# A change to a kernel

A Trainium2 kernel in Tile for eight cores. Each change is traced through the code before it is run; then its result is given, and at the end why.

## The inputs

From the reference program:

~~~python
D_MODEL = 2048
BATCH = 1
SEQ = 512
DEPTH = 1
D_MIX = D_MODEL
D_ATTN = D_MIX // 2
D_CONV = D_MIX - D_ATTN
ATTN_HEAD_DIM = 64
ATTN_VALUE_DIM = 2 * ATTN_HEAD_DIM
N_ATTN_HEADS = D_ATTN // ATTN_VALUE_DIM
QK_COLS = N_ATTN_HEADS * 2 * ATTN_HEAD_DIM
V_COLS = N_ATTN_HEADS * ATTN_VALUE_DIM
GLU_COLS = 2 * D_CONV
D_IN_PROJ = 2 * QK_COLS + V_COLS + GLU_COLS
CONV_WIDTH = 31
QUERY_BLOCK = 128
REL_BUCKETS = 32
REL_MAX_EXACT = REL_BUCKETS // 2
REL_MAX_DISTANCE = 128
PEER_HEADS = 8
PEER_N_KEYS = 128
PEER_N_EXPERTS = PEER_N_KEYS * PEER_N_KEYS
PEER_KEY_DIM = 256
PEER_HALF_DIM = PEER_KEY_DIM // 2
PEER_TOPK = 16
PEER_TOKEN_BLOCK = 128
LN_EPS = 1e-5
DEEPNORM_ALPHA = (2.0 * DEPTH) ** 0.25
DEEPNORM_BETA = (8.0 * DEPTH) ** -0.25
kernel_name = "hybrid_diffattn_conformer_peer_deepnorm"
_drawn_inputs = setup_float32
def setup_float32(seed: int = 0) -> dict:
    key = jax.random.key(0)
    ks = jax.random.split(key, 24)
    f32 = jnp.float32
    nrm = lambda k, shape: jax.random.normal(k, shape, f32)
    L = DEPTH
    return {
        "x": nrm(ks[0], (BATCH, SEQ, D_MODEL)),
        "w_in": nrm(ks[1], (L, D_MODEL, D_IN_PROJ)) * D_MODEL ** -0.5,
        "b_glu": 0.02 * nrm(ks[2], (L, GLU_COLS)),
        "conv_w": nrm(ks[3], (L, CONV_WIDTH, D_CONV)) * CONV_WIDTH ** -0.5,
        "conv_b": 0.02 * nrm(ks[4], (L, D_CONV)),
        "conv_ln_g": 1.0 + 0.02 * nrm(ks[5], (L, D_CONV)),
        "conv_ln_b": 0.02 * nrm(ks[6], (L, D_CONV)),
        "lambda_q1": 0.1 * nrm(ks[7], (L, ATTN_HEAD_DIM)),
        "lambda_k1": 0.1 * nrm(ks[8], (L, ATTN_HEAD_DIM)),
        "lambda_q2": 0.1 * nrm(ks[9], (L, ATTN_HEAD_DIM)),
        "lambda_k2": 0.1 * nrm(ks[10], (L, ATTN_HEAD_DIM)),
        "subln_g": 1.0 + 0.02 * nrm(ks[11], (L, ATTN_VALUE_DIM)),
        "rel_bias": 0.1 * nrm(ks[12], (REL_BUCKETS, N_ATTN_HEADS)),
        "w_out": nrm(ks[13], (L, D_MIX, D_MODEL)) * (D_MIX ** -0.5) * DEEPNORM_BETA,
        "ln1_g": 1.0 + 0.02 * nrm(ks[14], (L, D_MODEL)),
        "ln1_b": 0.02 * nrm(ks[15], (L, D_MODEL)),
        "peer_wq": nrm(ks[16], (L, D_MODEL, PEER_HEADS * PEER_KEY_DIM)) * D_MODEL ** -0.5,
        "peer_keys": nrm(ks[17], (L, PEER_HEADS, 2, PEER_N_KEYS, PEER_HALF_DIM)) * PEER_HALF_DIM ** -0.5,
        "peer_u": nrm(ks[18], (L, PEER_N_EXPERTS, D_MODEL)) * D_MODEL ** -0.5,
        "peer_v": nrm(ks[19], (L, PEER_N_EXPERTS, D_MODEL)) * DEEPNORM_BETA,
        "ln2_g": 1.0 + 0.02 * nrm(ks[20], (L, D_MODEL)),
        "ln2_b": 0.02 * nrm(ks[21], (L, D_MODEL)),
    }
def setup_float32(seed=0):
    import zlib
    import numpy as np
    out = dict(_drawn_inputs(seed))
    spreads = {}
    factors = {'b_glu': 2.91,
     'conv_ln_g': 2.832,
     'conv_ln_b': 3.117,
     'lambda_q2': 3.453,
     'lambda_k2': 5.172,
     'ln2_g': 8.247,
     'ln2_b': 7.945,
     'lambda_q1': 3.561,
     'lambda_k1': 4.627,
     'subln_g': 2.932}
    for name, (base, spread) in spreads.items():
        noise = np.random.default_rng([zlib.crc32(name.encode()), seed]).standard_normal(out[name].shape)
        drawn = base * np.exp(spread * noise) if base else spread * noise
        out[name] = __import__('jax').numpy.asarray(drawn.astype(out[name].dtype))
    for name, factor in factors.items():
        out[name] = (out[name] * factor).astype(out[name].dtype)
    return out
def setup_inputs():
    return {k: jnp.asarray(v).astype(jnp.bfloat16) for k, v in setup_float32(0).items()}
~~~

## The kernel

This version passes the check below.

~~~python
import math
import numpy as np
from concourse import mybir
import concourse.bass as bass
from concourse.kernels.custom_comms.mesh import tile_mesh_allgather_device, tile_mesh_alltoall_device
C8 = ("core_a", "core_b", "hbm")
BF = mybir.dt.bfloat16
HF = mybir.dt.float16
F32 = mybir.dt.float32
U32 = mybir.dt.uint32
ALU = mybir.AluOpType
ACT = mybir.ActivationFunctionType
AX = mybir.AxisListType
ALPHA = 2.0 ** 0.25
EPS = 1e-5
NEG = -1e30
G8 = [list(range(8))]
N_PE_T = 3
MB = mybir.EngineType
def input_shard_spec():
    return {
        "conv_w": (None, None, C8),
        "conv_b": (None, C8),
        "conv_ln_g": (None, C8),
        "conv_ln_b": (None, C8),
        "rel_bias": (None, C8),
        "w_out": (None, None, C8),
        "peer_wq": (None, None, C8),
        "peer_keys": (None, C8, None, None, None),
        "peer_u": (None, C8, None),
        "peer_v": (None, C8, None),
    }
def _bucket_onehot():
    j = np.arange(640)
    dist = 511 - j
    n = np.maximum(dist, 1).astype(np.float32)
    large = 16 + (np.log(n / 16) / math.log(8.0) * 16 + 1e-4).astype(np.int32)
    large = np.minimum(large, 31)
    b = np.where(dist < 16, np.maximum(dist, 0), large)
    oh = np.zeros((33, 640), np.float32)
    oh[b, j] = 1.0
    oh[:32, dist < 0] = 0.0
    oh[32, dist < 0] = 1.0
    return oh
def kernel(tc, ins, outs):
    nc = tc.nc
    out = outs[0]
    f16 = np.float16
    c_ident = nc.inline_tensor(np.eye(128).astype(f16), name="c_ident")
    c_blk = nc.inline_tensor((np.kron(np.eye(16), np.ones((8, 8))) / 2048.0).astype(np.float32), name="c_blk")
    c_iota = nc.inline_tensor(np.tile(np.arange(128).astype(f16), (128, 1)), name="c_iota")
    c_iota16 = nc.inline_tensor(np.tile(np.tile(np.repeat(np.arange(16), 16), 2).astype(f16), (128, 1)), name="c_iotas")
    c_oh = nc.inline_tensor(_bucket_onehot().astype(f16), name="c_oh")
    pid = nc.sync.partition_id()
    pida = nc.scalar.partition_id()
    V, S, PE, PL = nc.vector, nc.scalar, nc.tensor, nc.gpsimd
    with (
        tc.sbuf_pool(name="persist", bufs=1) as pp,
        tc.psum_pool(name="psum", bufs=1) as psp,
        tc.tile_pool(name="dram", bufs=1, space=bass.MemoryType.DRAM) as dp,
    ):
        NB = {"mm": 3, "tp": 2, "sm": 2, "g": 1}
        def bank(tag, shape=(128, 512), dt=F32):
            return psp.tile(list(shape), dt, name="b_" + tag, tag=tag, bufs=NB[tag])
        ut = [pp.tile([128, 16, 128], BF, name=f"ut{i}", tag=f"u{i}") for i in range(16)]
        x1T = pp.tile([128, 8, 2, 512], HF, name="x1T")
        wqs = pp.tile([128, 16, 256], BF, name="wqs")
        identb = pp.tile([128, 128], BF, name="identb")
        identh = pp.tile([128, 128], HF, name="identh")
        blk = pp.tile([128, 128], F32, name="blk")
        iota = pp.tile([128, 128], HF, name="iota")
        iotaX = pp.tile([128, 128, 16], HF, name="iotaX")
        iota16 = pp.tile([128, 2, 16, 16], HF, name="iota16")
        gb = pp.tile([128, 4, 256], BF, name="gb")
        cst = pp.tile([128, 8], F32, name="cst")
        keysT = pp.tile([128, 2, 128], BF, name="keysT")
        yn = pp.tile([128, 4, 256], HF, name="yn")
        V.memset(cst[:, 0:8], -0.5)
        with tc.sbuf_pool(name="ph1", bufs=1) as p1:
            xT = p1.tile([128, 16, 512], BF, name="xT")
            wsrc = ins["w_in"][0].rearrange("(k p) c -> p k c", p=128)
            offs = [4096, 3072, 0, 1024, 2048]
            w = [p1.tile([128, 16, 128], BF, name=f"w{i}", tag=f"w{i}") for i in range(5)]
            for lo, hi in ((0, 8), (8, 12), (12, 16)):
                nc.sync.dma_start_transpose(out=xT[:, lo:hi, :], in_=ins["x"][0, :, lo * 128:hi * 128])
            S.dma_start(out=identh[:], in_=c_ident[:, :])
            cwb = p1.tile([31, 128], BF, name="cwb")
            S.dma_start(out=cwb[:], in_=ins["conv_w"][0])
            vecs = p1.tile([128, 12], BF, name="vecs")
            vecf = p1.tile([128, 12], F32, name="vecf")
            def load_w(i, q, p):
                q.dma_start(out=w[i][:], in_=wsrc[:, :, bass.ds(p * 128 + offs[i], 128)])
            load_w(0, S, pida)
            load_w(1, S, pida)
            for i in range(2):
                S.dma_start(out=vecs[:, i:i + 1], in_=ins["b_glu"][0, bass.ds(pida * 128 + 1024 * i, 128)].unsqueeze(1))
            for i in range(2, 5):
                load_w(i, nc.sync, pid)
            cbz = p1.tile([128, 128], BF, name="cbz")
            PL.memset(cbz[:], 0.0)
            PL.dma_start(out=cbz[0:1, :], in_=ins["conv_b"][:, :])
            rbr = p1.tile([32, 1], BF, name="rbr")
            PL.dma_start(out=rbr[:], in_=ins["rel_bias"][:, :])
            oh = p1.tile([33, 640], HF, name="oh")
            PL.dma_start(out=oh[:], in_=c_oh[:, :])
            lamv = p1.tile([64, 4], BF, name="lamv")
            for i, nm in enumerate(("lambda_q1", "lambda_k1", "lambda_q2", "lambda_k2")):
                PL.dma_start(out=lamv[:, i:i + 1], in_=ins[nm][0].unsqueeze(1))
            for i, nm in enumerate(("conv_ln_g", "conv_ln_b", "subln_g")):
                PL.dma_start(out=vecs[:, 3 + i:4 + i], in_=ins[nm][0, 0:128].unsqueeze(1))
            onerow = p1.tile([128, 128], BF, name="onerow")
            ones = p1.tile([128, 128], F32, name="ones")
            hp = p1.tile([128, 544], HF, name="hp")
            q0 = p1.tile([128, 512], HF, name="q0")
            q1 = p1.tile([128, 512], HF, name="q1")
            wo = p1.tile([128, 16, 256], BF, name="wo")
            xo = p1.tile([128, 4, 256], BF, name="xo")
            kraw = p1.tile([128, 2, 128], BF, name="kraw")
            kT = p1.tile([128, 512], HF, name="kT")
            rbx = p1.tile([33, 128], BF, name="rbx")
            cb = p1.tile([128, 640], BF, name="cb")
            cbd = dp.tile([128 * 640], BF, name="cbd")
            TB = p1.tile([128, 512], BF, name="TB")
            diag = p1.tile([128, 31, 128], BF, name="diag", tag="diag")
            un = [p1.tile([128, 2048], BF, name=f"un{i}", tag=f"w{i}") for i in range(N_PE_T)]
            def load_un(i):
                nc.sync.dma_start(out=un[i][:], in_=ins["peer_u"][0, i * 128:(i + 1) * 128, :])
            def u_transpose(i):
                for hh in range(2):
                    ptu = bank("tp", (128, 8, 128), BF)
                    for k in range(8):
                        kk = hh * 8 + k
                        PE.transpose(ptu[:, k], un[i][:, kk * 128:(kk + 1) * 128], identb[:])
                    S.activation(ut[i][:, hh * 8:hh * 8 + 8], ptu[:], ACT.Copy)
            def rstd(dst, var, eps):
                PL.tensor_scalar(out=dst, in0=var, scalar1=eps, scalar2=None, op0=ALU.add)
                PL.tensor_tensor(out=dst, in0=dst, in1=cst[:, 0:dst.shape[1]], op=ALU.pow)
            with tc.manual_schedule(engines={MB.PE, MB.DVE, MB.Activation, MB.Pool, MB.SP}):
                V.memset(onerow[:], 0.0)
                V.memset(onerow[0:1, :], 1.0)
                V.memset(ones[:], 1.0)
                V.memset(hp[:, 0:30], 0.0)
                V.memset(rbx[32:33, :], NEG)
                PL.memset(q0[64:128, :], 0.0)
                PL.memset(q1[0:64, :], 0.0)
                V.tensor_copy(out=identb[:], in_=identh[:])
                pcw = bank("tp", (128, 32), BF)
                PE.transpose(pcw[:, 0:31], cwb[:], identb[0:31, 0:31])
                cwT = p1.tile([128, 31], F32, name="cwT")
                V.tensor_scalar(out=cwT[:], in0=pcw[:, 0:31], scalar1=0.5, scalar2=None, op0=ALU.mult)
                V.tensor_copy(out=rbx[0:32, :], in_=rbr[:].to_broadcast([32, 128]))
                for lo, n in ((0, 512), (512, 128)):
                    pb = bank("sm")
                    PE.matmul(pb[:, 0:n], rbx[:], oh[:, lo:lo + n], start=True, stop=True)
                    S.activation(cb[:, lo:lo + n], pb[:, 0:n], ACT.Copy)
                for j in range(31):
                    V.tensor_scalar(out=diag[:, j], in0=identb[:], scalar1=cwT[:, j:j + 1], scalar2=None, op0=ALU.mult)
                V.tensor_copy(out=vecf[:, 0:2], in_=vecs[:, 0:2])
                V.tensor_scalar(out=vecf[:, 1:2], in0=vecf[:, 1:2], scalar1=0.5, scalar2=None, op0=ALU.mult)
                V.tensor_copy(out=vecf[:, 3:6], in_=vecs[:, 3:6])
                V.tensor_scalar(out=vecf[:, 3:5], in0=vecf[:, 3:5], scalar1=0.5, scalar2=None, op0=ALU.mult)
                V.tensor_scalar(out=vecf[:, 5:6], in0=vecf[:, 5:6], scalar1=0.8, scalar2=None, op0=ALU.mult)
                prod = p1.tile([64, 2], F32, name="prod")
                lv = lamv[:].rearrange("p (a b) -> p a b", b=2)
                V.tensor_tensor(out=prod[:].unsqueeze(2), in0=lv[:, :, 0:1], in1=lv[:, :, 1:2], op=ALU.mult)
                nc.sync.dma_start(out=cbd[:].rearrange("(p f) -> p f", p=128), in_=cb[:])
                wov = ins["w_out"][0].rearrange("(k p) c -> p k c", p=128)
                nc.sync.dma_start(out=wo[:, 8:16], in_=wov[:, 8:16])
                nc.sync.dma_start(out=TB[:], in_=cbd[127:127 + 639 * 128].rearrange("(p f) -> p f", f=639)[:, 0:512])
                nc.sync.dma_start(out=wo[:, 0:8], in_=wov[:, 0:8])
                nc.sync.dma_start(out=xo[:], in_=ins["x"][0].rearrange("(q p) d -> p q d", p=128)[:, :, bass.ds(pid * 256, 256)])
                load_un(0)
                load_un(1)
                nc.sync.dma_start(out=wqs[:], in_=ins["peer_wq"][0].rearrange("(k p) c -> p k c", p=128))
                nc.sync.dma_start(out=kraw[:], in_=ins["peer_keys"][0, 0].rearrange("c n d -> n c d"))
                nc.sync.dma_start(out=blk[:], in_=c_blk[:, :])
                nc.sync.dma_start(out=iota[:], in_=c_iota[:, :])
                nc.sync.dma_start(out=iota16[:], in_=c_iota16[:, :].rearrange("p (c a b) -> p c a b", c=2, a=16))
                for i, nm in enumerate(("ln2_g", "ln2_b", "ln1_g", "ln1_b")):
                    nc.sync.dma_start(out=gb[:, i], in_=ins[nm][0].rearrange("(c f) -> c f", c=8).partition_broadcast(16))
                load_un(2)
                for i, (nm, lo) in enumerate((("ln1_g", 0), ("ln1_g", 128), ("ln1_b", 0), ("ln1_b", 128))):
                    nc.sync.dma_start(out=vecs[:, 6 + i:7 + i], in_=ins[nm][0, bass.ds(pid * 256 + lo, 128)].unsqueeze(1))
                pg = bank("mm")
                pa = bank("mm")
                for lo, hi in ((0, 8), (8, 12), (12, 16)):
                    for ps, i in ((pg, 0), (pa, 1)):
                        for k in range(lo, hi):
                            PE.matmul(ps[:], w[i][:, k, :], xT[:, k, :], start=(k == 0), stop=(k == 15))
                plam = bank("sm")
                PE.matmul(plam[:, 0:2], ones[0:64, :], prod[:], start=True, stop=True)
                th = p1.tile([128, 512], F32, name="th", tag="th")
                S.activation(th[:], pg[:], ACT.Tanh, bias=vecf[:, 1:2], scale=0.5)
                V.tensor_scalar(out=th[:], in0=th[:], scalar1=1.0, scalar2=None, op0=ALU.add)
                V.scalar_tensor_tensor(out=hp[:, 30:542], in0=pa[:], scalar=vecf[:, 0:1], in1=th[:], op0=ALU.add, op1=ALU.mult)
                elam = p1.tile([128, 2], F32, name="elam")
                S.activation(elam[:], plam[:, 0:2], ACT.Exp)
                nlam = p1.tile([128, 1], F32, name="nlam")
                V.tensor_tensor(out=nlam[:], in0=elam[:, 1:2], in1=elam[:, 0:1], op=ALU.subtract)
                V.tensor_scalar(out=nlam[:], in0=nlam[:], scalar1=-0.2, scalar2=None, op0=ALU.add)
                def proj(ps, i):
                    for k in range(16):
                        PE.matmul(ps[:], w[i][:, k, :], xT[:, k, :], start=(k == 0), stop=(k == 15))
                pq = bank("mm")
                proj(pq, 2)
                S.activation(q0[0:64, :], pq[0:64, :], ACT.Copy, scale=0.125)
                S.activation(q1[64:128, :], pq[64:128, :], ACT.Copy, scale=0.125)
                pk = bank("mm")
                proj(pk, 3)
                V.tensor_copy(out=kT[:], in_=pk[:])
                pc = bank("sm", (128, 4, 128))
                bs = p1.tile([128, 4, 6], F32, name="bs")
                def conv(t):
                    for j in range(31):
                        PE.matmul(pc[:, t], hp[:, t * 128 + j:t * 128 + j + 128], diag[:, j], start=(j == 0), stop=False)
                    PE.matmul(pc[:, t], onerow[:], cbz[:], start=False, stop=True)
                    V.bn_stats(out=bs[:, t], in_=pc[:, t])
                bsa = p1.tile([128, 8, 24], F32, name="bsa")
                mvc = p1.tile([128, 4, 2], F32, name="mvc")
                rsc = p1.tile([128, 4], F32, name="rsc")
                bsv = bsa[:].rearrange("p r (t s) -> p t r s", t=4)
                mixo = p1.tile([128, 512], HF, name="mixo")
                mixc = p1.tile([128, 8, 512], HF, name="mixc", tag="diag")
                def conv_ln():
                    for t in range(4):
                        V.bn_aggr(out=mvc[:, t], in_=bsv[:, t])
                    rstd(rsc[:], mvc[:, :, 1], EPS)
                def conv_act():
                    zc = p1.tile([128, 4, 128], HF, name="zc")
                    ptc = bank("tp", (128, 4, 128), HF)
                    for t in range(4):
                        V.tensor_scalar(out=zc[:, t], in0=pc[:, t], scalar1=mvc[:, t, 0:1], scalar2=rsc[:, t:t + 1], op0=ALU.subtract, op1=ALU.mult)
                        PE.transpose(ptc[:, t], zc[:, t], identh[:])
                    th2 = p1.tile([128, 512], F32, name="th2", tag="th")
                    zz = p1.tile([128, 512], F32, name="zz")
                    pcv = ptc[:].rearrange("p t f -> p (t f)")
                    for c in (slice(0, 256), slice(256, 512)):
                        V.tensor_scalar(out=zz[:, c], in0=pcv[:, c], scalar1=vecf[:, 3:4], scalar2=vecf[:, 4:5], op0=ALU.mult, op1=ALU.add)
                        S.activation(th2[:, c], pcv[:, c], ACT.Tanh, bias=vecf[:, 4:5], scale=vecf[:, 3:4])
                        V.scalar_tensor_tensor(out=mixo[:, c], in0=th2[:, c], scalar=1.0, in1=zz[:, c], op0=ALU.add, op1=ALU.mult)
                    tile_mesh_allgather_device(tc, mixc[:], mixo[:], "R p f -> S p R f", replica_groups=G8)
                pexp = p1.tile([128, 4, 2, 512], HF, name="pexp")
                zsum = p1.tile([128, 4, 2], F32, name="zsum")
                nmx = p1.tile([128, 4, 2], F32, name="nmx")
                vt = p1.tile([128, 4, 128], HF, name="vt")
                pv = bank("g", (128, 4, 128))
                rz = p1.tile([128, 4], F32, name="rz")
                sc1 = p1.tile([128, 4], F32, name="sc1")
                ez = p1.tile([128, 4], F32, name="ez")
                ss = p1.tile([128, 4], F32, name="ss")
                mixa = [p1.tile([128, 8, 256], HF, name=f"mixa{h}") for h in range(2)]
                PT = [None] * 4
                pts = [None] * 4
                po = [None] * 2
                def score(qb):
                    n = 128 * (qb + 1)
                    for c, qc in ((0, q0), (1, q1)):
                        ps = bank("mm")
                        PE.matmul(ps[:, 0:n], qc[:, qb * 128:(qb + 1) * 128], kT[:, 0:n], start=True, stop=False)
                        PE.matmul(ps[:, 0:n], identb[:], TB[:, 512 - n:512], start=False, stop=True)
                        V.tensor_reduce(out=nmx[:, qb, c:c + 1], in_=ps[:, 0:n], axis=AX.X, op=ALU.max, negate=True)
                        S.activation(pexp[:, qb, c, 0:n], ps[:, 0:n], ACT.Exp, bias=nmx[:, qb, c:c + 1], accum_out=zsum[:, qb, c:c + 1])
                def vproj(t):
                    for k in range(16):
                        PE.matmul(pv[:, t], xT[:, k, t * 128:(t + 1) * 128], w[4][:, k, :], start=(k == 0), stop=(k == 15))
                    S.activation(vt[:, t], pv[:, t], ACT.Copy)
                def att_p(qb):
                    n = 128 * (qb + 1)
                    sl = slice(qb, qb + 1)
                    V.reciprocal(out=rz[:, sl], in_=zsum[:, qb, 1:2])
                    V.scalar_tensor_tensor(out=sc1[:, sl], in0=zsum[:, qb, 0:1], scalar=nlam[:, 0:1], in1=rz[:, sl], op0=ALU.mult, op1=ALU.mult)
                    P = p1.tile([128, 512], HF, name="P", tag="P", bufs=2)
                    V.scalar_tensor_tensor(out=P[:, 0:n], in0=pexp[:, qb, 1, 0:n], scalar=sc1[:, sl], in1=pexp[:, qb, 0, 0:n], op0=ALU.mult, op1=ALU.add)
                    pts[qb] = bank("tp", (128, 512), HF)
                    for kb in range(qb + 1):
                        PE.transpose(pts[qb][:, kb * 128:(kb + 1) * 128], P[:, kb * 128:(kb + 1) * 128], identh[:])
                def att_t(qb):
                    n = 128 * (qb + 1)
                    PT[qb] = p1.tile([128, 512], HF, name=f"PT{qb}")
                    V.tensor_copy(out=PT[qb][:, 0:n], in_=pts[qb][:, 0:n])
                def att_b(qb):
                    if qb % 2 == 0:
                        po[qb // 2] = bank("sm", (128, 2, 128))
                    p_ = po[qb // 2][:, qb % 2]
                    for kb in range(qb + 1):
                        PE.matmul(p_, PT[qb][:, kb * 128:(kb + 1) * 128], vt[:, kb], start=(kb == 0), stop=(kb == qb))
                    junk = p1.tile([128, 128], F32, name="junk", tag="junk", bufs=2)
                    S.activation(junk[:], p_, ACT.Square, accum_out=ss[:, qb:qb + 1])
                def att_s(h):
                    hs = slice(2 * h, 2 * h + 2)
                    V.scalar_tensor_tensor(out=ez[:, hs], in0=zsum[:, hs, 0], scalar=EPS, in1=zsum[:, hs, 0], op0=ALU.mult, op1=ALU.mult)
                    V.scalar_tensor_tensor(out=ss[:, hs], in0=ss[:, hs], scalar=1.0 / 128, in1=ez[:, hs], op0=ALU.mult, op1=ALU.add)
                    PL.tensor_tensor(out=ss[:, hs], in0=ss[:, hs], in1=cst[:, 0:2], op=ALU.pow)
                def att_c(h):
                    pt2 = bank("tp", (128, 2, 128), HF)
                    for qb in (2 * h, 2 * h + 1):
                        on = p1.tile([128, 128], HF, name="on", tag="on", bufs=2)
                        V.tensor_scalar(out=on[:], in0=po[h][:, qb % 2], scalar1=ss[:, qb:qb + 1], scalar2=None, op0=ALU.mult)
                        PE.transpose(pt2[:, qb % 2], on[:], identh[:])
                    mo = p1.tile([128, 256], HF, name=f"mo{h}")
                    V.tensor_scalar(out=mo[:], in0=pt2[:].rearrange("p a b -> p (a b)"), scalar1=vecf[:, 5:6], scalar2=None, op0=ALU.mult)
                    tile_mesh_allgather_device(tc, mixa[h][:], mo[:], "R p f -> S p R f", replica_groups=G8)
                y = p1.tile([128, 4, 256], F32, name="y")
                bs2 = p1.tile([128, 4, 6], F32, name="bs2")
                mv1 = p1.tile([128, 4, 2], F32, name="mv1")
                rs1 = p1.tile([128, 4], F32, name="rs1")
                x1o = [p1.tile([128, 2, 256], HF, name=f"x1o{h}") for h in range(2)]
                bsa2 = [p1.tile([128, 8, 12], F32, name=f"bsa2{h}") for h in range(2)]
                pw = [None] * 4
                def wout_c(t):
                    pw[t] = bank("mm" if t < 3 else "g")
                    for k in range(8):
                        PE.matmul(pw[t][:, 0:256], mixc[:, k, t * 128:(t + 1) * 128], wo[:, 8 + k, :], start=(k == 0), stop=False)
                def wout_a(h):
                    for t in (2 * h, 2 * h + 1):
                        for k in range(8):
                            PE.matmul(pw[t][:, 0:256], mixa[h][:, k, (t % 2) * 128:(t % 2 + 1) * 128], wo[:, k, :], start=False, stop=(k == 7))
                        V.scalar_tensor_tensor(out=y[:, t], in0=pw[t][:, 0:256], scalar=1.0 / ALPHA, in1=xo[:, t], op0=ALU.mult, op1=ALU.add)
                        V.bn_stats(out=bs2[:, t], in_=y[:, t])
                    tile_mesh_allgather_device(tc, bsa2[h][:], bs2[:, 2 * h:2 * h + 2].rearrange("p t s -> p (t s)"), "R p f -> S p R f", replica_groups=G8)
                def ln1(h):
                    bv = bsa2[h][:].rearrange("p r (t s) -> p t r s", t=2)
                    for t in (2 * h, 2 * h + 1):
                        V.bn_aggr(out=mv1[:, t], in_=bv[:, t % 2])
                    rstd(rs1[:, 2 * h:2 * h + 2], mv1[:, 2 * h:2 * h + 2, 1], EPS / (ALPHA * ALPHA))
                    ptx = bank("tp", (128, 2, 2, 128), HF)
                    for t in (2 * h, 2 * h + 1):
                        V.tensor_scalar(out=yn[:, t], in0=y[:, t], scalar1=mv1[:, t, 0:1], scalar2=rs1[:, t:t + 1], op0=ALU.subtract, op1=ALU.mult)
                        for b in range(2):
                            PE.transpose(ptx[:, b, t % 2], yn[:, t, b * 128:(b + 1) * 128], identh[:])
                    for b in range(2):
                        V.tensor_scalar(out=x1o[h][:, b], in0=ptx[:, b].rearrange("p a f -> p (a f)"), scalar1=vecf[:, 6 + b:7 + b], scalar2=vecf[:, 8 + b:9 + b], op0=ALU.mult, op1=ALU.add)
                    tile_mesh_allgather_device(tc, x1T[:, :, :, h * 256:(h + 1) * 256], x1o[h][:], "R p b f -> S p R b f", replica_groups=G8)
                for t in range(4):
                    conv(t)
                    score(t)
                tile_mesh_allgather_device(tc, bsa[:], bs[:].rearrange("p t s -> p (t s)"), "R p f -> S p R f", replica_groups=G8)
                att_p(0)
                att_p(1)
                att_t(0)
                att_t(1)
                vproj(0)
                vproj(1)
                att_b(0)
                att_b(1)
                att_s(0)
                conv_ln()
                att_p(2)
                att_p(3)
                att_t(2)
                vproj(2)
                att_c(0)
                att_t(3)
                conv_act()
                vproj(3)
                att_b(2)
                att_b(3)
                att_s(1)
                u_transpose(0)
                att_c(1)
                for t in range(4):
                    wout_c(t)
                wout_a(0)
                V.tensor_copy(out=vecf[:, 6:10], in_=vecs[:, 6:10])
                wout_a(1)
                u_transpose(1)
                ln1(0)
                u_transpose(2)
                ln1(1)
                for c in range(2):
                    pk_ = bank("tp", (128, 128), BF)
                    PE.transpose(pk_[:], kraw[:, c], identb[:])
                    S.activation(keysT[:, c], pk_[:], ACT.Copy)
        x1 = x1T[:].rearrange("p r b f -> p (r b) f")
        with tc.sbuf_pool(name="ph2", bufs=1, reuse_waits="tile") as p2:
            q2 = p2.tile([128, 2, 512], HF, name="q2")
            he = p2.tile([128, 4, 16, 128], HF, name="he")
            vv = []
            def load_v(i):
                t_ = p2.tile([128, 2048], BF, name=f"vv{i}") if i < 4 else pp.tile([128, 2048], BF, name=f"vv{i}", tag=f"u{i - 4}")
                nc.sync.dma_start(out=t_[:], in_=ins["peer_v"][0, i * 128:(i + 1) * 128, :])
                vv.append(t_)
            sps = {}
            pkrs = {}
            def sub_scores(t):
                sps[t] = ps = bank("sm")
                for c in range(2):
                    PE.matmul(ps[:, c * 128:(c + 1) * 128], q2[:, c, t * 128:(t + 1) * 128], keysT[:, c], start=True, stop=True)
            def topk(t):
                ps = sps[t]
                def tl(shape, dt, name):
                    return p2.tile(shape, dt, name=name, tag=name, bufs=2)
                v12 = tl([128, 2, 16], F32, "v12")
                i12 = tl([128, 2, 16], U32, "i12")
                s2t = tl([128, 2, 128], F32, "s2t")
                for c in range(2):
                    sl = ps[:, c * 128:(c + 1) * 128]
                    V.max(out=v12[:, c, 0:8], in_=sl)
                    V.match_replace(out=s2t[:, c], in_to_replace=v12[:, c, 0:8], in_values=sl, imm_value=-3e38)
                    V.max_index(out=i12[:, c, 0:8], in_max=v12[:, c, 0:8], in_values=sl)
                    V.max(out=v12[:, c, 8:16], in_=s2t[:, c])
                    V.max_index(out=i12[:, c, 8:16], in_max=v12[:, c, 8:16], in_values=s2t[:, c])
                cand = tl([128, 16, 16], F32, "cand")
                V.tensor_tensor(out=cand[:], in0=v12[:, 0].unsqueeze(2).to_broadcast([128, 16, 16]), in1=v12[:, 1].unsqueeze(1).to_broadcast([128, 16, 16]), op=ALU.add)
                sc = tl([128, 16], F32, "sc")
                ci = tl([128, 16], U32, "ci")
                cf = cand[:].rearrange("p a b -> p (a b)")
                cand2 = tl([128, 256], F32, "cand2")
                V.max(out=sc[:, 0:8], in_=cf)
                V.match_replace(out=cand2[:], in_to_replace=sc[:, 0:8], in_values=cf, imm_value=-3e38)
                V.max_index(out=ci[:, 0:8], in_max=sc[:, 0:8], in_values=cf)
                V.max(out=sc[:, 8:16], in_=cand2[:])
                V.max_index(out=ci[:, 8:16], in_max=sc[:, 8:16], in_values=cand2[:])
                nm = tl([128, 2], F32, "nm")
                V.tensor_scalar(out=nm[:, 0:1], in0=sc[:, 0:1], scalar1=-0.5, scalar2=None, op0=ALU.mult)
                ee = tl([128, 2, 16], F32, "ee")
                S.activation(ee[:, 0], sc[:], ACT.Tanh, bias=nm[:, 0:1], scale=0.5)
                V.tensor_scalar(out=ee[:, 1], in0=ee[:, 0], scalar1=-1.0, scalar2=1.0, op0=ALU.mult, op1=ALU.add)
                V.reciprocal(out=ee[:, 1], in_=ee[:, 1])
                V.scalar_tensor_tensor(out=ee[:, 0], in0=ee[:, 0], scalar=1.0, in1=ee[:, 1], op0=ALU.add, op1=ALU.mult, accum_out=nm[:, 1:2])
                V.reciprocal(out=nm[:, 0:1], in_=nm[:, 1:2])
                pkr = tl([128, 3, 16], HF, "pkr")
                V.tensor_scalar(out=pkr[:, 0], in0=ee[:, 0], scalar1=nm[:, 0:1], scalar2=1.0 / ALPHA, op0=ALU.mult, op1=ALU.mult)
                ab = tl([128, 2, 16], U32, "ab")
                V.tensor_scalar(out=ab[:, 0], in0=ci[:], scalar1=4, scalar2=None, op0=ALU.logical_shift_right)
                V.tensor_scalar(out=ab[:, 1], in0=ci[:], scalar1=15, scalar2=None, op0=ALU.bitwise_and)
                abf = tl([128, 2, 16], HF, "abf")
                V.tensor_copy(out=abf[:], in_=ab[:])
                eq = tl([128, 2, 16, 16], HF, "eq")
                V.tensor_tensor(out=eq[:], in0=abf[:].unsqueeze(2).to_broadcast([128, 2, 16, 16]), in1=iota16[:], op=ALU.is_equal)
                V.tensor_tensor(out=eq[:], in0=eq[:], in1=i12[:].unsqueeze(3).to_broadcast([128, 2, 16, 16]), op=ALU.mult)
                with nc.allow_low_precision(reason="one nonzero term per sum, an integer below 128"):
                    V.tensor_reduce(out=pkr[:, 1:3], in_=eq[:].rearrange("p c a k -> p c k a"), axis=AX.X, op=ALU.add)
                pkrs[t] = pkr
            def send(t):
                pt3 = bank("tp", (128, 128), HF)
                PE.transpose(pt3[0:48, :], pkrs[t][:].rearrange("p c k -> p (c k)"), identh[:])
                pkt = p2.tile([48, 128], HF, name="pkt", tag="pkt", bufs=2)
                S.activation(pkt[:], pt3[0:48, :], ACT.Copy)
                pr = p2.tile([128, 3, 16], HF, name="pr", tag="pr", bufs=4)
                tile_mesh_alltoall_device(tc, pr[:], pkt[:].rearrange("q (s j) -> q s j", s=8), "R (c k) S j -> S (R k) c j", sizes={"c": 3}, replica_groups=G8)
                prs[t] = pr
            def onehots(t):
                pr = prs[t]
                def bc(c):
                    return pr[:, c].unsqueeze(1).to_broadcast([128, 128, 16])
                A = p2.tile([128, 128, 16], HF, name="A", tag="A", bufs=1)
                B = p2.tile([128, 128, 16], HF, name="B", tag="B", bufs=1)
                V.tensor_tensor(out=B[:], in0=iotaX[:], in1=bc(2), op=ALU.is_equal)
                V.tensor_tensor(out=A[:], in0=iotaX[:], in1=bc(1), op=ALU.is_equal)
                V.tensor_tensor(out=A[:], in0=A[:], in1=bc(0), op=ALU.mult)
                oneh[t] = (A, B, p2.tile([128, 8, 16, 16], HF, name="gs", tag="gs", bufs=2))
            def gmat(t, j4):
                A, B, gs = oneh[t]
                pgm = bank("g" if j4 == 2 else "tp")
                for jj in range(4):
                    PE.matmul(pgm[:, jj * 128:(jj + 1) * 128], B[:, :, j4 * 4 + jj], A[:, :, j4 * 4 + jj], start=True, stop=True)
                S.activation(gs[:].rearrange("p s i t -> p (s i) t")[:, :, j4 * 4:(j4 + 1) * 4], pgm[:].rearrange("p (t c) -> p c t", t=4), ACT.Copy)
            def gsend(t):
                gs = oneh[t][2]
                gr = p2.tile([128, 8, 256], HF, name="gr", tag="gr", bufs=2)
                tile_mesh_alltoall_device(tc, gr[:], gs[:].rearrange("p s i t -> p s (i t)"), replica_groups=G8)
                grs[t] = gr
            grs = {}
            oneh = {}
            prs = {}
            xr = p2.tile([128, 4, 256], HF, name="xr")
            def wq(h):
                for c in range(2):
                    ps = bank("mm")
                    for k in range(16):
                        PE.matmul(ps[:, 0:256], wqs[:, k, c * 128:(c + 1) * 128], x1[:, k, h * 256:(h + 1) * 256], start=(k == 0), stop=(k == 15))
                    S.activation(q2[:, c, h * 256:(h + 1) * 256], ps[:, 0:256], ACT.Copy)
            def umul(i):
                ps = bank("mm")
                for k in range(16):
                    PE.matmul(ps[:], ut[i][:, k, :], x1[:, k], start=(k == 0), stop=(k == 15))
                S.activation(he[:, :, i, :], ps[:].rearrange("p (t f) -> p t f", t=4), ACT.Gelu)
                if i < 12:
                    load_v(i + 4)
            with tc.manual_schedule(engines={MB.PE, MB.DVE, MB.Activation, MB.Pool, MB.SP}):
                tile_mesh_alltoall_device(tc, xr[:], yn[:], "R (S a) q f -> S (a R) q f", replica_groups=G8)
                for i in range(N_PE_T, 16):
                    nc.sync.dma_start_transpose(out=ut[i][:], in_=ins["peer_u"][0, i * 128:(i + 1) * 128, :])
                for i in range(4):
                    load_v(i)
                wq(0)
                sub_scores(0)
                sub_scores(1)
                wq(1)
                umul(0)
                topk(0)
                umul(1)
                umul(2)
                send(0)
                sub_scores(2)
                V.tensor_copy(out=iotaX[:], in_=iota[:].unsqueeze(2).to_broadcast([128, 128, 16]))
                topk(1)
                umul(3)
                umul(4)
                send(1)
                sub_scores(3)
                topk(2)
                umul(5)
                umul(6)
                send(2)
                topk(3)
                umul(7)
                umul(8)
                send(3)
                onehots(0)
                for t in range(4):
                    umul(9 + 2 * t)
                    for j4 in range(4):
                        gmat(t, j4)
                    gsend(t)
                    if t < 3:
                        onehots(t + 1)
                        umul(10 + 2 * t)
                for t in range(4):
                    V.tensor_tensor(out=xr[:, t], in0=xr[:, t], in1=gb[:, 2], op=ALU.mult)
                    V.tensor_tensor(out=xr[:, t], in0=xr[:, t], in1=gb[:, 3], op=ALU.add)
            def gate(t):
                hv = he[:, t].rearrange("p i (r j) -> p i r j", r=8)
                gv = grs[t][:].rearrange("p r (i j) -> p i r j", i=16)
                for q in range(4):
                    qs = slice(q * 4, q * 4 + 4)
                    V.tensor_tensor(out=hv[:, qs], in0=hv[:, qs], in1=gv[:, qs], op=ALU.mult)
            parts = {}
            def vmul(t, d4):
                if d4 == 0:
                    parts[t] = p2.tile([128, 2048], HF, name="part", tag="part", bufs=2)
                part = parts[t]
                ps = bank("mm")
                for i in range(16):
                    PE.matmul(ps[:], he[:, t, i, :], vv[i][:, d4 * 512:(d4 + 1) * 512], start=(i == 0), stop=(i == 15))
                if d4 % 2 == 0:
                    S.activation(part[:, d4 * 512:(d4 + 1) * 512], ps[:], ACT.Copy)
                else:
                    V.tensor_copy(out=part[:, d4 * 512:(d4 + 1) * 512], in_=ps[:])
            zs = {}
            def reduce(t):
                rec = p2.tile([128, 8, 256], HF, name="rec", tag="rec", bufs=2)
                tile_mesh_alltoall_device(tc, rec[:], parts[t][:].rearrange("p (c f) -> p c f", c=8), "R (S a) c f -> S (a c) R f", replica_groups=G8)
                z = p2.tile([128, 256], F32, name="z", tag="z", bufs=2)
                sz = p2.tile([128, 4], F32, name="sz", tag="sz", bufs=2)
                if t < 3:
                    r1 = p2.tile([128, 4, 256], F32, name="r1", tag="r1")
                    V.tensor_tensor(out=r1[:], in0=rec[:, 0:4], in1=rec[:, 4:8], op=ALU.add)
                    V.tensor_tensor(out=r1[:, 0:2], in0=r1[:, 0:2], in1=r1[:, 2:4], op=ALU.add)
                    V.tensor_tensor(out=r1[:, 0], in0=r1[:, 0], in1=r1[:, 1], op=ALU.add)
                    src = r1[:, 0]
                else:
                    pz = bank("sm")
                    for r in range(8):
                        PE.matmul(pz[:, 0:256], identh[:], rec[:, r], start=(r == 0), stop=(r == 7))
                    src = pz[:, 0:256]
                V.scalar_tensor_tensor(out=z[:], in0=src, scalar=1.0, in1=xr[:, t], op0=ALU.mult, op1=ALU.add, accum_out=sz[:, 0:1])
                zq = p2.tile([128, 256], F32, name="zq", tag="zq", bufs=2)
                S.activation(zq[:], z[:], ACT.Square, accum_out=sz[:, 1:2])
                zs[t] = (z, sz)
            def ln2(t):
                z, sz = zs[t]
                pst = bank("g")
                PE.matmul(pst[:, 0:2], blk[:], sz[:, 0:2], start=True, stop=True)
                mv = p2.tile([128, 4], F32, name="mv", tag="mv", bufs=2)
                V.tensor_copy(out=mv[:, 0:2], in_=pst[:, 0:2])
                V.tensor_tensor(out=mv[:, 2:3], in0=mv[:, 0:1], in1=mv[:, 0:1], op=ALU.mult)
                V.scalar_tensor_tensor(out=mv[:, 2:3], in0=mv[:, 1:2], scalar=EPS / (ALPHA * ALPHA), in1=mv[:, 2:3], op0=ALU.add, op1=ALU.subtract)
                PL.tensor_tensor(out=mv[:, 3:4], in0=mv[:, 2:3], in1=cst[:, 0:1], op=ALU.pow)
                zn = p2.tile([128, 256], HF, name="zn", tag="zn", bufs=2)
                V.tensor_scalar(out=zn[:], in0=z[:], scalar1=mv[:, 0:1], scalar2=mv[:, 3:4], op0=ALU.subtract, op1=ALU.mult)
                V.tensor_tensor(out=zn[:], in0=zn[:], in1=gb[:, 0], op=ALU.mult)
                fz = p2.tile([128, 256], BF, name="fz", tag="fz", bufs=2)
                V.tensor_tensor(out=fz[:], in0=zn[:], in1=gb[:, 1], op=ALU.add)
                fo = p2.tile([128, 8, 256], BF, name="fo", tag="fo", bufs=2)
                tile_mesh_allgather_device(tc, fo[:], fz[:], "R p f -> S p R f", replica_groups=G8)
                od = out[0, t * 128:(t + 1) * 128, :].rearrange("(r a) (c f) -> (a c) r f", r=8, c=8)
                nc.sync.dma_start(out=od, in_=fo[:])
            with tc.manual_schedule(engines={MB.PE, MB.Pool, MB.DVE, MB.Activation}):
                gate(0)
                for t in range(4):
                    for d4 in range(4):
                        if d4 == 2:
                            if t < 3:
                                gate(t + 1)
                            if t > 0:
                                reduce(t - 1)
                        if d4 == 3 and t > 0:
                            ln2(t - 1)
                        vmul(t, d4)
                reduce(3)
                ln2(3)
~~~

## The check

Each version is built for the chip and then run in the instruction-level simulator with its race detector on. The run must end, and the outputs must be finite and agree with the reference within bounds. A version can fail by a data race, a semaphore race, a deadlock, NaN or inf, wrong values, a read of memory that it has not written, or a refusal by the build. The simulator fills memory that was never written with NaN and refuses most reads of bytes that still belong to an earlier tile. Tile gives a tile its slot at its first write; tiles of one tag take their slots in the order in which the code first writes them, while other ready work may be reordered; a deadlock over slots is found when the kernel is built.

## Change 1, to the kernel above

~~~diff
--- before.py
+++ after.py
@@ -198,16 +198,6 @@
                 nlam = p1.tile([128, 1], F32, name="nlam")
                 V.tensor_tensor(out=nlam[:], in0=elam[:, 1:2], in1=elam[:, 0:1], op=ALU.subtract)
                 V.tensor_scalar(out=nlam[:], in0=nlam[:], scalar1=-0.2, scalar2=None, op0=ALU.add)
-                def proj(ps, i):
-                    for k in range(16):
-                        PE.matmul(ps[:], w[i][:, k, :], xT[:, k, :], start=(k == 0), stop=(k == 15))
-                pq = bank("mm")
-                proj(pq, 2)
-                S.activation(q0[0:64, :], pq[0:64, :], ACT.Copy, scale=0.125)
-                S.activation(q1[64:128, :], pq[64:128, :], ACT.Copy, scale=0.125)
-                pk = bank("mm")
-                proj(pk, 3)
-                V.tensor_copy(out=kT[:], in_=pk[:])
                 pc = bank("sm", (128, 4, 128))
                 bs = p1.tile([128, 4, 6], F32, name="bs")
                 def conv(t):
@@ -239,6 +229,22 @@
                         S.activation(th2[:, c], pcv[:, c], ACT.Tanh, bias=vecf[:, 4:5], scale=vecf[:, 3:4])
                         V.scalar_tensor_tensor(out=mixo[:, c], in0=th2[:, c], scalar=1.0, in1=zz[:, c], op0=ALU.add, op1=ALU.mult)
                     tile_mesh_allgather_device(tc, mixc[:], mixo[:], "R p f -> S p R f", replica_groups=G8)
+                for t in range(4):
+                    conv(t)
+                tile_mesh_allgather_device(tc, bsa[:], bs[:].rearrange("p t s -> p (t s)"), "R p f -> S p R f", replica_groups=G8)
+                def proj(ps, i, lo, hi):
+                    for k in range(lo, hi):
+                        PE.matmul(ps[:], w[i][:, k, :], xT[:, k, :], start=(k == 0), stop=(k == 15))
+                pq = bank("mm")
+                proj(pq, 2, 0, 16)
+                S.activation(q0[0:64, :], pq[0:64, :], ACT.Copy, scale=0.125)
+                S.activation(q1[64:128, :], pq[64:128, :], ACT.Copy, scale=0.125)
+                conv_ln()
+                pk = bank("mm")
+                proj(pk, 3, 0, 5)
+                conv_act()
+                proj(pk, 3, 5, 16)
+                V.tensor_copy(out=kT[:], in_=pk[:])
                 pexp = p1.tile([128, 4, 2, 512], HF, name="pexp")
                 zsum = p1.tile([128, 4, 2], F32, name="zsum")
                 nmx = p1.tile([128, 4, 2], F32, name="nmx")
@@ -331,35 +337,35 @@
                     for b in range(2):
                         V.tensor_scalar(out=x1o[h][:, b], in0=ptx[:, b].rearrange("p a f -> p (a f)"), scalar1=vecf[:, 6 + b:7 + b], scalar2=vecf[:, 8 + b:9 + b], op0=ALU.mult, op1=ALU.add)
                     tile_mesh_allgather_device(tc, x1T[:, :, :, h * 256:(h + 1) * 256], x1o[h][:], "R p b f -> S p R b f", replica_groups=G8)
-                for t in range(4):
-                    conv(t)
-                    score(t)
-                tile_mesh_allgather_device(tc, bsa[:], bs[:].rearrange("p t s -> p (t s)"), "R p f -> S p R f", replica_groups=G8)
+                score(0)
+                vproj(0)
+                score(1)
+                vproj(1)
                 att_p(0)
+                score(2)
+                vproj(2)
+                att_t(0)
                 att_p(1)
-                att_t(0)
+                score(3)
+                vproj(3)
                 att_t(1)
-                vproj(0)
-                vproj(1)
                 att_b(0)
+                att_p(2)
                 att_b(1)
                 att_s(0)
-                conv_ln()
-                att_p(2)
+                att_t(2)
                 att_p(3)
-                att_t(2)
-                vproj(2)
+                att_b(2)
+                att_t(3)
+                wout_c(0)
                 att_c(0)
-                att_t(3)
-                conv_act()
-                vproj(3)
-                att_b(2)
                 att_b(3)
                 att_s(1)
+                wout_c(1)
+                wout_c(2)
+                att_c(1)
+                wout_c(3)
                 u_transpose(0)
-                att_c(1)
-                for t in range(4):
-                    wout_c(t)
                 wout_a(0)
                 V.tensor_copy(out=vecf[:, 6:10], in_=vecs[:, 6:10])
                 wout_a(1)
@@ -378,7 +384,7 @@
             vv = []
             def load_v(i):
                 t_ = p2.tile([128, 2048], BF, name=f"vv{i}") if i < 4 else pp.tile([128, 2048], BF, name=f"vv{i}", tag=f"u{i - 4}")
-                nc.sync.dma_start(out=t_[:], in_=ins["peer_v"][0, i * 128:(i + 1) * 128, :])
+                PL.dma_start(out=t_[:], in_=ins["peer_v"][0, i * 128:(i + 1) * 128, :])
                 vv.append(t_)
             sps = {}
             pkrs = {}
@@ -435,7 +441,7 @@
             def send(t):
                 pt3 = bank("tp", (128, 128), HF)
                 PE.transpose(pt3[0:48, :], pkrs[t][:].rearrange("p c k -> p (c k)"), identh[:])
-                pkt = p2.tile([48, 128], HF, name="pkt", tag="pkt", bufs=2)
+                pkt = p2.tile([48, 128], HF, name="pkt", tag="pkt", bufs=4)
                 S.activation(pkt[:], pt3[0:48, :], ACT.Copy)
                 pr = p2.tile([128, 3, 16], HF, name="pr", tag="pr", bufs=4)
                 tile_mesh_alltoall_device(tc, pr[:], pkt[:].rearrange("q (s j) -> q s j", s=8), "R (c k) S j -> S (R k) c j", sizes={"c": 3}, replica_groups=G8)
@@ -458,7 +464,7 @@
                 S.activation(gs[:].rearrange("p s i t -> p (s i) t")[:, :, j4 * 4:(j4 + 1) * 4], pgm[:].rearrange("p (t c) -> p c t", t=4), ACT.Copy)
             def gsend(t):
                 gs = oneh[t][2]
-                gr = p2.tile([128, 8, 256], HF, name="gr", tag="gr", bufs=2)
+                gr = p2.tile([128, 8, 256], HF, name="gr", tag="gr", bufs=4)
                 tile_mesh_alltoall_device(tc, gr[:], gs[:].rearrange("p s i t -> p s (i t)"), replica_groups=G8)
                 grs[t] = gr
             grs = {}
@@ -476,44 +482,44 @@
                 for k in range(16):
                     PE.matmul(ps[:], ut[i][:, k, :], x1[:, k], start=(k == 0), stop=(k == 15))
                 S.activation(he[:, :, i, :], ps[:].rearrange("p (t f) -> p t f", t=4), ACT.Gelu)
-                if i < 12:
-                    load_v(i + 4)
             with tc.manual_schedule(engines={MB.PE, MB.DVE, MB.Activation, MB.Pool, MB.SP}):
                 tile_mesh_alltoall_device(tc, xr[:], yn[:], "R (S a) q f -> S (a R) q f", replica_groups=G8)
                 for i in range(N_PE_T, 16):
                     nc.sync.dma_start_transpose(out=ut[i][:], in_=ins["peer_u"][0, i * 128:(i + 1) * 128, :])
-                for i in range(4):
-                    load_v(i)
                 wq(0)
                 sub_scores(0)
                 sub_scores(1)
                 wq(1)
+                topk(0)
                 umul(0)
-                topk(0)
                 umul(1)
-                umul(2)
                 send(0)
                 sub_scores(2)
-                V.tensor_copy(out=iotaX[:], in_=iota[:].unsqueeze(2).to_broadcast([128, 128, 16]))
                 topk(1)
+                umul(2)
                 umul(3)
-                umul(4)
                 send(1)
                 sub_scores(3)
                 topk(2)
+                umul(4)
                 umul(5)
-                umul(6)
                 send(2)
                 topk(3)
+                V.tensor_copy(out=iotaX[:], in_=iota[:].unsqueeze(2).to_broadcast([128, 128, 16]))
+                umul(6)
                 umul(7)
+                send(3)
+                for i in range(4):
+                    load_v(i)
                 umul(8)
-                send(3)
                 onehots(0)
                 for t in range(4):
                     umul(9 + 2 * t)
                     for j4 in range(4):
                         gmat(t, j4)
                     gsend(t)
+                    for i in range(4 + 3 * t, 7 + 3 * t):
+                        load_v(i)
                     if t < 3:
                         onehots(t + 1)
                         umul(10 + 2 * t)
@@ -540,7 +546,7 @@
                     V.tensor_copy(out=part[:, d4 * 512:(d4 + 1) * 512], in_=ps[:])
             zs = {}
             def reduce(t):
-                rec = p2.tile([128, 8, 256], HF, name="rec", tag="rec", bufs=2)
+                rec = p2.tile([128, 8, 256], HF, name="rec", tag="gs", bufs=2)
                 tile_mesh_alltoall_device(tc, rec[:], parts[t][:].rearrange("p (c f) -> p c f", c=8), "R (S a) c f -> S (a c) R f", replica_groups=G8)
                 z = p2.tile([128, 256], F32, name="z", tag="z", bufs=2)
                 sz = p2.tile([128, 4], F32, name="sz", tag="sz", bufs=2)
~~~

### Trace

1. The hunks, in the diff's order.
 - `proj`, `pq` and `pk` leave their place before `pc`.
 - A new block follows `conv_act`: four `conv`, the `bsa` gather, `pq`, `conv_ln`, then `pk` in k ranges 0–5 and 5–16 with `conv_act` between. Tags mm, sm, tp, diag, th.
 - The attention order changes. `wout_c` interleaves with `att_c`, and `u_transpose(0)` goes later. Tags mm, tp, sm, g.
 - `load_v` moves from `nc.sync` to `PL`.
 - `pkt` gets 4 buffers and `gr` gets 4.
 - `load_v` leaves `umul`. `topk(0)` and the `iotaX` copy move, `umul` calls shift, and loads go in after `send(3)` and after each `gsend`. Tags u0–u11.
 - `rec` takes tag "gs".

2. New block, names and data. `conv`, `conv_ln`, `conv_act`, `bsa`, `mixo` and `mixc` are all defined above it. `conv` reads `hp`, written at 0:30 by memset and at 30:542 by the GLU line. Its last read ends at 384+30+128=542, inside. The `bsa` gather follows all four `bn_stats`, and `conv_ln` reads after it. `proj(pk, 3, 0, 5)` carries `start` at k=0, and the second call carries `stop` at k=15, so all 16 k are covered once.

3. Could the open `pk` group lose its partial sum while `conv_act` runs? The Trainium skill (PSUM page) states that a first matmul clears written-bits over its own 2 KiB bank only. Between the halves PE issues only transposes into `ptc`, a "tp" bank. `pk` is an mm bank, so its bits stay.

4. Slots of mm (3). The order is pg, pa, pq, pk, eight score tiles, then pw0–pw2. pk takes pg's slot after Tanh has read it. Scores reuse slots after Exp reads them, and V issues each `tensor_reduce` before anything that depends on it. The last score is in `score(3)`, ahead of `wout_c(0)`. pw0, pw1 and pw2 then fill all three, and no other mm tile is asked for until `wout_a` frees them. pw3 uses g, and `vproj(3)` with its copy precedes it.

5. Slots of sm (2). The order is pb, pb, plam, pc, po0, po1. po0 is written at `att_b(0)` in plam's slot. po1 is written at `att_b(2)`, while po0 still waits for `att_c(0)`. Its slot must be pc's, and pc's last reader is the `zc` line in `conv_act`, now much earlier. No cycle.

6. Slots of tp (2). The order begins pcw, ptc, pts0, pts1, pts2, pts3, pt2, pt2, ptu. pts2 is asked for after `att_t(0)`, and pts3 after `att_t(1)` and `att_t(2)`. pt2 of `att_c(0)` follows `att_t(3)`. At every request an earlier reader on V is already ahead in V's order. P has two buffers: P of 2 needs the transposes of P of 0, ahead on PE.

7. Producers before readers. `att_b(1)` needs PT1 (`att_t(1)`) and vt 0–1. `att_b(2)` needs PT2 and vt 0–2, and `att_b(3)` needs PT3 and vt 3. Each is earlier in the code. `wout_c(0)` reads `mixc`, gathered in `conv_act`. `mixc` shares the slot of `diag`, whose last reads are in `conv(3)`, already ahead on PE.

8. Can SP block? `load_un(2)` needs w2, whose last reader is `proj(pq, 2, 0, 16)`, now behind the convolution. If SP waits there, does PE wait on a later SP item first? `conv` needs `diag`, `hp`, `onerow` and `cbz`, none loaded after `load_un(2)`. `proj(pq)` needs xT and w2, loaded earlier. PE reaches the collective-dependent transposes only after `proj(pq)`. So w2 is freed whichever queue the collective uses. un0 and un1 need only the pg and pa matmuls.

9. Written-bits and bank sharing on pv and po. Each `vproj(t)` is a complete group in columns t of the g bank before the next starts, and a clear affects no open group. S reading column t while PE starts t+1 touches one bank, and the tracker orders same-bank pairs of two engines. The same holds for po with Square and for pc with `bn_stats`.

10. Second schedule. `sub_scores(2)` asks for an sm slot held by sps 0, whose last reader is in `topk(0)`, before it. `sub_scores(3)` follows `topk(1)`. pkr has 2 buffers: `topk(2)` rewrites the first after `send(0)`. `topk(0)` now precedes `umul(0)`, so S holds Tanh before Gelu, and Tanh waits only on V, whose inputs are already issued on PE. `iotaX` is written after `topk(3)` and before `onehots(0)`, on V.
 `umul` trips: 0–8 outside; then 9, 10; 11, 12; 13, 14; 15. All sixteen slices of `he` are written.

11. Loads of `peer_v`. First 0–3 into p2 tiles. t=0 gives 4, 5, 6 over u0–u2. t=1 gives 7, 8, 9 over u3–u5. t=2 gives 10, 11, 12 over u6–u8. t=3 gives 13, 14, 15 over u9–u11. The last readers are `umul(2)`, `umul(5)`, `umul(8)` and `umul(11)`; at t=3 `umul(11)` was issued at t=1. The Pool queue therefore never waits on PE work that needs later Pool work. `vv` is appended in order 0–15, matching `vv[i]`. A plain same-dtype DRAM-to-SBUF copy from Pool is legal by the DMA page of the Trainium skill, and the rows are 4 KiB contiguous. Completion order against SP does not matter, since `vmul` depends on the tiles.

12. `rec` in tag gs. The first writes run gs0, gs1, gs2, gs3, rec0, rec1, rec2, rec3, with two slots. rec0 waits for `gsend(2)` to have read gs2, and rec1 for `gsend(3)`. Both sizes are 8·256·2 = 4096 B. Could a peer write rec0 while gs2 here is still being sent? A peer must wait for this core's ready signal, which follows the slot's release. The collective's body is left out; the language gives it ready signals its peers wait for. rec2 waits for the reads of rec0 in `reduce(0)`. No reader of gs needs `reduce`, so there is no cycle.

13. Space in bytes per partition. Persist: 65536+16384+8192+256+256+512+256+4096+1024+2048+32+512+2048 = 101152.
 Phase 2: q2 2048, he 16384, vv0–3 16384, the `topk` tiles 9856, pkt 1024, pr 384, A and B 8192, gs/rec 8192, gr 16384, xr 2048, part 8192, z 2048, sz 64, r1 4096, zq 2048, mv 64, zn 1024, fz 1024, fo 8192.
 The `topk` tiles are 256+256+2048+2048+128+128+2048+64+256+192+256+128+2048 = 9856.
 The phase sums to 107648, and the total is 208800 against about 212,800: about 4,000 left. The net change is +512 (pkt), since gr +8192 cancels rec −8192. It fits.

14. Weighing. No new read precedes its write, and no slot request lacks a release earlier in the engines' orders. The riskiest new access is `rec` in the gs slots, written from other cores. It is closed by `gsend(2)` and `gsend(3)` preceding `reduce(0)` and `reduce(1)` and by the wait for the slot. Next is `load_un(2)` behind the later `proj(pq, 2, 0, 16)`, closed because PE meets that before any collective result. The residual risk is in the unprinted collective. The forecast is a pass.

Verdict before the run: it passes the check (chance of passing: 80 in 100).

### Result

The version passed the check.

## Why change 1 passed

A near version deadlocked:

~~~text
concourse.bass_interp.DeadlockException: Deadlock detected!
Tile gr_1724 (needed by I-1726, InstRemoteDMABroadcastHostgenTriggerAnt from custom_comms/mesh.py::135) is waiting for a slot of tag 'gr' (without tag= or offset=, a tile's tag is its name) of pool 'ph2' (bufs=2); all of that tag's slots are held by gr_1566, gr_1645.
If the tiles on a line above must be live at the same time, raise bufs= for their tag or give some of them another tag.
Core 0, ins I-1727, InstRegisterAlu from custom_comms/mesh.py::135 deadlocked waiting for instruction I-1726, InstRemoteDMABroadcastHostgenTriggerAnt from custom_comms/mesh.py::135 to start in instruction I-1727
[cut]
~~~

From that version to this one:

~~~diff
--- before.py
+++ after.py
@@ -465,5 +465,5 @@
             def gsend(t):
                 gs = oneh[t][2]
-                gr = p2.tile([128, 8, 256], HF, name="gr", tag="gr", bufs=2)
+                gr = p2.tile([128, 8, 256], HF, name="gr", tag="gr", bufs=4)
                 tile_mesh_alltoall_device(tc, gr[:], gs[:].rearrange("p s i t -> p s (i t)"), replica_groups=G8)
                 grs[t] = gr
@@ -547,5 +547,5 @@
             zs = {}
             def reduce(t):
-                rec = p2.tile([128, 8, 256], HF, name="rec", tag="rec", bufs=2)
+                rec = p2.tile([128, 8, 256], HF, name="rec", tag="gs", bufs=2)
                 tile_mesh_alltoall_device(tc, rec[:], parts[t][:].rearrange("p (c f) -> p c f", c=8), "R (S a) c f -> S (a c) R f", replica_groups=G8)
                 z = p2.tile([128, 256], F32, name="z", tag="z", bufs=2)
~~~

The rule comes from the message: while two `gr` tiles hold both slots, a third `gr` cannot start.

The risky place is the run of four `gsend` calls. Each takes a `gr`, and the only reader of `grs[t]` is `gate(t)`, in the last block after all four. `bufs=4` gives every `gsend` its own slot, so none waits for a gate.

The near version had `bufs=2`. Its message names gr_1724 waiting while gr_1566 and gr_1645 hold both slots, most likely the tiles of `gsend(3)`, `gsend(1)` and `gsend(2)`. I-1727 stands behind I-1726, the collective's instruction.

The opening kernel also has `bufs=2` and passes. There `load_v` ran on `nc.sync`; here it runs on `PL`, with the loads of 10 to 15 after `gsend(2)`. Whether that is what protected it is not shown. The rest of the cycle is cut: in the printed code `gate(0)` needs `he` and the first `gr`, not those loads.

`rec` under tag "gs" pays for the added 8192 bytes. With its own two slots the sum is 216992, above about 212,800; no run of that version is shown. `rec` takes over each slot after the gs tile there is sent.

On a chip. No chip run of this version is shown, and a pass in the simulator leaves that open.

The trace in hindsight. Step 13's sums recount: 101152 and 107648 make 208800, with about 4,000 left. Step 12 decided the `rec` slots, but no step tested the `gr` slots; beyond the list of hunks in step 1, `gr` appears only in the byte sum, so the hazard that the near version met was never closed. Step 11 argued that the Pool queue never waits on PE work that needs later Pool work, without asking what a Pool wait for a `gr` slot would hold back. The pass settles for the simulator the doubts about `load_un(2)` and about `rec` reusing gs slots. Steps 12 and 14 rested partly on the unprinted collective.

To carry over. When loads move onto the queue that issues collectives, count the receive tiles written before their first reader is issued against that tag's `bufs`, and recount the space if slots are added.
